# A change to a kernel

A Trainium2 kernel in raw Bass for eight cores. Each change is traced through the code before it is run; then its result is given, and at the end why.

## The inputs

From the reference program:

~~~python
D_MODEL = 1024
BATCH = 16
SEQ = 256
DEPTH = 1
DEC_BATCH = 8
DEC_SEQ = 1024
PAST_LEN = 512
GRID_W = 64
N_DIFF_HEADS = 6
DIFF_HEAD_DIM = 64
DIFF_V_DIM = 2 * DIFF_HEAD_DIM
N_FOURIER_HEADS = 4
FOURIER_HEAD_DIM = 64
D_FOURIER = N_FOURIER_HEADS * FOURIER_HEAD_DIM
D_ATTN = N_DIFF_HEADS * DIFF_V_DIM
D_MIX = D_FOURIER + D_ATTN
D_QK = N_DIFF_HEADS * 2 * DIFF_HEAD_DIM
D_IN = D_FOURIER + 2 * D_QK + D_ATTN
D_FF = 2816
CONV_W = 3
ROPE_THETA = 10000.0
EPS = 1e-6
Q_BLOCK = 128
def setup_inputs(seed: int = 0) -> dict:
    key = jax.random.key(seed)
    ks = jax.random.split(key, 26)
    f32 = jnp.float32
    def nrm(k, shape, s):
        return jax.random.normal(k, shape, f32) * s
    return {
        'x_prompt': nrm(ks[0], (BATCH, SEQ, D_MODEL), 1.0),
        'x_sample': nrm(ks[1], (DEC_BATCH, DEC_SEQ, D_MODEL), 1.0),
        'cache_k': nrm(ks[2], (DEC_BATCH, DEPTH, N_DIFF_HEADS, PAST_LEN, 2, DIFF_HEAD_DIM), 1.0),
        'cache_v': nrm(ks[3], (DEC_BATCH, DEPTH, N_DIFF_HEADS, PAST_LEN, DIFF_V_DIM), 1.0),
        'c': nrm(ks[4], (DEC_BATCH, D_MODEL), 1.0),
        'c_ctx': nrm(ks[5], (D_MODEL,), 1.0),
        'norm1_g': 1.0 + nrm(ks[6], (DEPTH, D_MODEL), 0.02),
        'norm2_g': 1.0 + nrm(ks[7], (DEPTH, D_MODEL), 0.02),
        'w_ada': nrm(ks[8], (DEPTH, D_MODEL, 6 * D_MODEL), 0.5 * D_MODEL ** -0.5),
        'b_ada': nrm(ks[9], (DEPTH, 6 * D_MODEL), 0.02),
        'w_in': nrm(ks[10], (DEPTH, D_MODEL, D_IN), D_MODEL ** -0.5),
        'q_norm_g': 1.0 + nrm(ks[11], (DEPTH, DIFF_HEAD_DIM), 0.02),
        'k_norm_g': 1.0 + nrm(ks[12], (DEPTH, DIFF_HEAD_DIM), 0.02),
        'lam_q1': nrm(ks[13], (DEPTH, DIFF_HEAD_DIM), 0.1),
        'lam_k1': nrm(ks[14], (DEPTH, DIFF_HEAD_DIM), 0.1),
        'lam_q2': nrm(ks[15], (DEPTH, DIFF_HEAD_DIM), 0.1),
        'lam_k2': nrm(ks[16], (DEPTH, DIFF_HEAD_DIM), 0.1),
        'subln_g': 1.0 + nrm(ks[17], (DEPTH, DIFF_V_DIM), 0.02),
        'w_out': nrm(ks[18], (DEPTH, D_MIX, D_MODEL), D_MIX ** -0.5),
        'w_gate': nrm(ks[19], (DEPTH, D_MODEL, D_FF), D_MODEL ** -0.5),
        'w_up': nrm(ks[20], (DEPTH, D_MODEL, D_FF), D_MODEL ** -0.5),
        'conv_w': nrm(ks[21], (DEPTH, CONV_W, D_FF), CONV_W ** -0.5),
        'conv_b': nrm(ks[22], (DEPTH, D_FF), 0.02),
        'w_down': nrm(ks[23], (DEPTH, D_FF, D_MODEL), D_FF ** -0.5),
    }
~~~

## The kernel

This version passes the check below. Parts that the changes do not touch are left out, as marked.

~~~python
import numpy as np
import ml_dtypes
import concourse.bass as bass
import concourse.mybir as mybir
from concourse.bass_utils import run_bass_kernel_spmd
from contextlib import ExitStack
F32 = mybir.dt.float32
BF16 = mybir.dt.bfloat16
AF = mybir.ActivationFunctionType
ALU = mybir.AluOpType
D = 1024
H = 6
DFF = 2816
NFC = DFF // 128
EPS = 1e-6
LAM_INIT = 0.8 - 0.6 * 1.0
NCORES = 8
NTOK = 1536
NV = 171
V_BADA, V_N1, V_N2, V_CS, V_CC, V_CW, V_CB, V_QG, V_KG, V_SG = 0, 48, 56, 64, 72, 80, 146, 168, 169, 170
def build_nc():
    nc = bass.Bass("TRN2", target_bir_lowering=False)
    def din(name, shape, dt=F32):
        return nc.dram_tensor(name, list(shape), dt, kind="ExternalInput").ap()
    def dout(name, shape, dt=F32):
        return nc.dram_tensor(name, list(shape), dt, kind="ExternalOutput").ap()
# ... lines 27 to 36 left out
    w_down = din("w_down", [8, 128, NFC, 128])
    c_bf = din("c_bf", [128, 4, 128], BF16)
    c_rope = din("c_rope", [128, 2, 1024])
    c_dftc = din("c_dftc", [128, 256], BF16)
    c_dfts = din("c_dfts", [128, 8, 2048], BF16)
    c_dftp = din("c_dftp", [128, 2, 512], BF16)
    yT = dout("yT", [128, 3, 8, 512])
    nkT = dout("nkT", [128, H, 512])
    nv = dout("nv", [2, H, 256, 128])
    es = ExitStack()
    with es:
        def sb(name, shape, dt=F32):
            return es.enter_context(nc.sbuf_tensor(name, list(shape), dt))
        def sem(name):
            return es.enter_context(nc.semaphore(name))
        ps_all = es.enter_context(nc.psum_tensor("ps_all", [128, 4096], F32))
        def bank(i, n=512, off=0):
            return ps_all[:, i * 512 + off: i * 512 + off + n]
        vec = sb("vec", [128, NV])
        cbf = sb("cbf", [128, 4, 128], BF16)
# ... lines 57 to 62 left out
        lamb = sb("lamb", [128, 256])
        epsc = sb("epsc", [128, 1])
        tmp16 = sb("tmp16", [128, 3, 16])
        dftc = sb("dftc", [128, 256], BF16)[:]
        dftp = sb("dftp", [128, 2, 512], BF16)[:]
        lamjunk = sb("lamjunk", [128, 128])
        R0 = 73728
        ARENA_BYTES = R0 + 129024
        arena = sb("arena", [128, ARENA_BYTES // 4])
        def carve(off, shape, dt=F32):
            n = 1
            for s_ in shape[1:]:
                n *= s_
            if dt == F32:
                assert off + 4 * n <= ARENA_BYTES
                ap = arena[:, off // 4: off // 4 + n]
            else:
                assert off + 2 * n <= ARENA_BYTES
                ap = arena[:, off // 4: off // 4 + n // 2].bitcast(BF16)
            if len(shape) == 3:
                ap = ap.rearrange("p (a b) -> p a b", a=shape[1])
            elif len(shape) == 4:
                ap = ap.rearrange("p (a b c) -> p a b c", a=shape[1], b=shape[2])
            return ap
        x = [carve(b * 16384, [128, 8, 512]) for b in range(3)]
        hT = carve(49152, [128, 8, NTOK], BF16)
        mixT = hT
# ... lines 90 to 94 left out
        V_own = carve(R0, [128, 12, 768], BF16)
        qT = carve(R0 + 18432, [128, 6, NTOK], BF16)
        kT_own = carve(R0 + 36864, [128, 6, NTOK], BF16)
        xfT = carve(R0 + 55296, [128, 2, NTOK], BF16)
        win_slots = [carve(R0 + 61440 + i * 8192, [128, 8, 512], BF16) for i in range(3)]
        sq_r = [carve(R0 + 86016 + i * 1024, [128, 512], BF16) for i in range(2)]
        qnb_r = [carve(R0 + 88064 + i * 1024, [128, 512], BF16) for i in range(2)]
# ... lines 102 to 107 left out
        kst_r = [carve(R0 + 118784 + i * 2048, [128, 512]) for i in range(2)]
        kT_cache = carve(R0 + 122880, [128, 6, 512], BF16)
        V_cache = carve(R0 + 61440, [128, 4, 768], BF16)
        dfts = carve(R0 + 67584, [128, 8, 2048], BF16)
        u_tok = carve(R0 + 100352, [128, 12, 512], BF16)
        E_r = [carve(R0 + 67584 + i * 2048, [128, 2, 512], BF16) for i in range(3)]
        o3 = R0 + 73728
        zcS = [carve(o3 + i * 2048, [128, 512]) for i in range(2)]; o3 += 4096
# ... lines 116 to 120 left out
        NPS = 3
# ... lines 122 to 130 left out
        NGU = 6
# ... lines 132 to 146 left out
        d_rope, d_dftc, d_dftp, d_dfts, d_vc, d_wout, d_ck = [
            sem("d_" + n) for n in ("rope", "dftc", "dftp", "dfts", "vc", "wout", "ck")]
# ... lines 149 to 166 left out
        pj_mm = sem("pj_mm")
        xf_cp = sem("xf_cp")
# ... lines 169 to 176 left out
        t2_ok = sem("t2_ok")
        qk_ok = sem("qk_ok")
        kc_ok = sem("kc_ok")
        v_mm = sem("v_mm")
# ... lines 181 to 184 left out
        fu_eva = sem("fu_eva")
        fu_evd = sem("fu_evd")
        f2_mm = sem("f2_mm")
        f2_eva = sem("f2_eva")
        f2_evd = sem("f2_evd")
        qk_mm = sem("qk_mm")
        e_ok = sem("e_ok")
        av_mm = sem("av_mm")
        ab_a = sem("ab_a")
# ... lines 194 to 222 left out
        units = []
# ... lines 224 to 227 left out
        NU = len(units)
        def q_unit(i):
            return units[i][1:] if 0 <= i < NU and units[i][0] == "q" else None
        def rope_no(u):
            return sum(1 for x_ in range(6, u) if order[x_][1] < 2)
        def rope_before(u):
            last = [x_ for x_ in range(6, u - 1) if order[x_][1] < 2 and x_ % 2 == u % 2]
            return rope_no(last[-1]) + 1 if last else 0
        def kp_no(u):
            return sum(1 for x_ in range(6, u) if order[x_][1] == 2 and order[x_][0] >= 8)
        def last_unit(g):
            return max(u for u in range(42) if order[u][0] // 4 == g)
# ... lines 240 to 242 left out
        for gi, (hh, q0, nq, p_) in enumerate(groups):
# ... lines 244 to 246 left out
        NA = len(aun)
# ... lines 248 to 274 left out
        def means_before(t, banks):
            done = [x[1] for u in range(max(0, t - 2)) for x in fin_at[u] if x[0] == "c1" and mean_bank[x[1]] in banks]
            return max(done) + 1 if done else 0
        def fin_bufs(g):
            if groups[g][2] == 256:
                s_ = g % NPS
                return zcP[0][s_], zcP[1][s_], ocP[0][s_], ocP[1][s_], ofP[s_], osqP[s_], olnP[s_]
            return zcS[0], zcS[1], ocS[0], ocS[1], ofS, osqS, olnS
        def oz_banks(g):
            if groups[g][2] == 256:
                bO, bZ = (4, 5) if g % 2 == 0 else (6, 7)
                return bank(bO, 256, 0), bank(bO, 256, 256), bank(bZ, 256, 0), bank(bZ, 256, 256)
            return bank(4), bank(5), bank(6), bank(7)
        def k_tile(g, ti):
            hh, q0, nq, p_ = groups[g]
            j = 8 + 2 * p_ + ti if nq == 256 else ti
            if nq == 512 and ti >= 8:
                return kT_cache[:, hh, (ti - 8) * 128:(ti - 7) * 128]
            return kT_own[:, hh, j * 128:(j + 1) * 128]
        def v_tile(g, ti):
            hh, q0, nq, p_ = groups[g]
            j = 8 + 2 * p_ + ti if nq == 256 else ti
            if nq == 512 and ti >= 8:
                return V_cache[:, ti - 8, hh * 128:(hh + 1) * 128]
            return V_own[:, j, hh * 128:(hh + 1) * 128]
        f2 = [(fc, [8 + 2 * p_, 9 + 2 * p_], dftp, 256, 1024 + 256 * p_, 0, 256) for p_ in range(2) for fc in range(2)] \
            + [(fc, list(range(8)), dfts, 1024, 0, c0, 512) for fc in range(2) for c0 in (0, 512)]
        def ffn_bank(f, i):
            return (6 * f + i) % 8
        def taps(ap, a, e):
            return ap[:, 1024:1536].rearrange("p (s t) -> p s t", s=2)[:, :, a:e]
        def pe_program(h):
            def ada_part(j, slots, landed, done, bk):
                for qq in range(4):
                    h.wait_ge(landed[qq], done)
                    for c2 in range(2):
                        c = 2 * qq + c2
                        for k in range(8):
                            ins = h.matmul(bank(bk, 2, 2 * c), slots[qq][:, k, c2 * 128:(c2 + 1) * 128], sT[:, k, :], start=(k == 0), stop=(k == 7))
                    ins.then_inc(ada_mm, 1)
            def sumsq1(b):
                h.wait_ge(sq1_ok, 2 * b + 2)
                for k in range(8):
                    ins = h.matmul(bank(b), ones_bf, sq1[:, k, :], start=(k == 0), stop=(k == 7))
                ins.then_inc(ss1_mm, 1)
            h.wait_ge(d_cbf, 16)
            h.wait_ge(s_pre, 3)
# ... lines 322 to 326 left out
            for t in range(NU + 4):
                d = q_unit(t - 4)
                if d and d[0] >= 2 and d[1] < 2:
# ... lines 330 to 332 left out
                    if w > 0:
                        h.wait_ge(t2_ok, w)
                    h.matmul(bank(5), perm, qnb_r[u % 2], start=True, stop=True).then_inc(rot_mm, 1)
                c_ = q_unit(t - 2)
                if c_ and c_[0] >= 2:
# ... lines 338 to 340 left out
                    if v >= 2:
                        h.wait_ge(ln_ok, v - 1)
                    h.matmul(bank(3 + u % 2), blk64, sq_r[u % 2], start=True, stop=True).then_inc(ms_mm, 1)
                if t >= NU:
                    continue
                step = units[t]
                if step[0] == "q":
# ... lines 348 to 354 left out
                    if 3 <= u < 9:
                        h.wait_ge(xf_cp, u - 2)
                    if u >= 9:
                        h.wait_ge(qn_ok, u - 8)
                    for k in range(8):
                        ins = h.matmul(bank(u % 3), win_slots[g % 3][:, k, mc * 128:(mc + 1) * 128], hT[:, k, b * 512:(b + 1) * 512],
                                       start=(k == 0), stop=(k == 7))
                    ins.then_inc(pj_mm, 1)
                else:
                    j = step[1]
# ... lines 365 to 368 left out
            for i in range(12):
# ... lines 370 to 379 left out
                for k in range(8):
                    ins = h.matmul(bank(B7), hT[:, k, i * 128:(i + 1) * 128], win_slots[1][:, k, :], start=(k == 0), stop=(k == 7))
                ins.then_inc(v_mm, 1)
            h.wait_ge(d_dftc, 16)
            h.wait_ge(xf_cp, 6)
            h.wait_ge(qn_ok, 36)
            for i in range(12):
                if i == 3:
                    h.wait_ge(v_eva, 12)
                    h.wait_ge(v_evd, 12)
                if i >= 4 and i % 2 == 0:
                    h.wait_ge(fu_eva, i // 2 - 1)
                if i >= 4 and i % 2 == 1:
                    h.wait_ge(fu_evd, i // 2 - 1)
                for fc in range(2):
                    ins = h.matmul(bank(i % 4, 256, fc * 256), xfT[:, fc, i * 128:(i + 1) * 128], dftc, start=True, stop=True)
                ins.then_inc(fu_mm, 1)
            h.wait_ge(fu_eva, 6)
            h.wait_ge(fu_evd, 6)
            h.wait_ge(d_dftp, 16)
            for n, (fc, tiles, table, ns, tok0, c0, ncol) in enumerate(f2):
                if n == 4:
                    h.wait_ge(d_dfts, 16)
                if n >= 4 and n % 2 == 0:
                    h.wait_ge(f2_evd, n // 2 - 1)
                if n >= 4 and n % 2 == 1:
                    h.wait_ge(f2_eva, n // 2 - 1)
                idx = 0
                for jl, j in enumerate(tiles):
                    for cs in range(2):
                        ins = h.matmul(bank(n % 4, ncol), u_tok[:, j, fc * 256 + cs * 128: fc * 256 + cs * 128 + 128],
                                       table[:, jl, cs * ns + c0: cs * ns + c0 + ncol], start=(idx == 0), stop=(idx == 2 * len(tiles) - 1))
                        idx += 1
                ins.then_inc(f2_mm, 1)
            def mean_of(g, u):
                nq = groups[g][2]
                h.wait_ge(f_sq, g + 1)
                if mean_bank[g] < 4:
                    h.wait_ge(e_ok, min(u + 2, NA))
                else:
                    h.wait_ge(ab_d, aun[u][0])
                    if g > 0:
                        h.wait_ge(f_ln, g)
                h.matmul(bank(mean_bank[g], nq), mean128, fin_bufs(g)[5], start=True, stop=True).then_inc(f_mm, 1)
            h.wait_ge(qk_ok, 24)
            h.wait_ge(kc_ok, 6)
            h.wait_ge(d_ck, 16)
            h.wait_ge(f2_eva, 4)
            h.wait_ge(f2_evd, 4)
            h.wait_ge(v_cast, 4)
            for t in range(NA + 2):
                if t < NA:
# ... lines 432 to 440 left out
                    h.matmul(bank(pr[0], nq), kt[0:64, :], qT[0:64, hh, q0:q0 + nq], start=True, stop=True)
                    h.matmul(bank(pr[1], nq), kt[64:128, :], qT[64:128, hh, q0:q0 + nq], start=True, stop=True).then_inc(qk_mm, 1)
                u = t - 2
                if u < 0:
# ... lines 445 to 460 left out
                E = E_r[u % 3]
# ... lines 462 to 478 left out
            def sumsq2(j):
                h.wait_ge(sq2_ok, j + 1)
                if j % 8 == 0 and j >= 16:
                    h.wait_ge(ln2_ok, j // 8 - 1)
                h.matmul(bank(4 + (j // 8) % 2), ones_bf, sq2[j % 3], start=(j % 8 == 0), stop=(j % 8 == 7)).then_inc(ss2_mm, 1)
# ... lines 484 to 513 left out
            def up_block(f, b):
                if f == 0:
                    h.wait_ge(ln2_ok, 2 if b < 2 else 3)
                elif b == 2:
                    h.wait_ge(uT_ok, 3 * (f - 1) + 1)
                for k in range(8):
                    ins = h.matmul(bank(ffn_bank(f, 3 + b)), wu_r[f % NGU][:, k, :], hT[:, k, b * 512:(b + 1) * 512], start=(k == 0), stop=(k == 7))
                ins.then_inc(u_mm, 1)
# ... lines 522 to 547 left out
        def down_bank(j):
            return (6 * NFC + j) % 8
        def act_program(h):
# ... lines 551 to 554 left out
            def rstd_of(b):
                h.wait_ge(ss1_mm, b + 1)
                h.activation(out=rstd1[b], in_=bank(b), func=AF.Ln, scale=1.0 / D, bias=epsc[:]).then_inc(ln1_ok, 1)
                h.wait_ge(ln1_ok, b + 1)
                h.activation(out=rstd1[b], in_=rstd1[b], func=AF.Exp, scale=-0.5).then_inc(rs1_ok, 1)
            def h_odd(b):
                cnd = 0 if b < 2 else 1
                h.wait_ge(xn_ok, b + 1)
                if b == 0:
                    h.wait_ge(s_G, 1)
                    h.wait_ge(ada_ev, 2)
                for k in range(5, 8):
                    h.activation(out=hT[:, k, b * 512:(b + 1) * 512], in_=xn[b][:, k, :], func=AF.Identity,
                                 scale=G1[:, k, cnd:cnd + 1], bias=mods[:, 0, k, cnd:cnd + 1]).then_inc(h_a, 1)
# ... lines 569 to 579 left out
            for t in range(NU + 4):
# ... lines 581 to 592 left out
                if s_:
                    m, b, u = s_
                    h.wait_ge(pj_mm, u + 1)
                    if m < 2:
                        h.activation(out=xfT[:, m, b * 512:(b + 1) * 512], in_=bank(u % 3), func=AF.Copy).then_inc(xf_cp, 1)
                    else:
                        v = u - 6
                        if v >= 2:
                            h.wait_ge(ms_mm, v - 1)
                        h.activation(out=sq_r[u % 2], in_=bank(u % 3), func=AF.Square).then_inc(sq_ok, 1)
                if c_ and c_[0] >= 2:
                    m, b, u = c_
                    if b < 2:
                        h.wait_ge(qn_ok, u - 5)
                        if rope_before(u) > 0:
                            h.wait_ge(rot_mm, rope_before(u))
                        h.activation(out=qnb_r[u % 2], in_=qn_r[u % 2], func=AF.Copy).then_inc(cast_ok, 1)
                    elif m >= 8:
                        h.wait_ge(qn_ok, u - 5)
                        h.activation(out=kT_own[:, m - 8, 1024:1536], in_=kst_r[(m - 8) % 2], func=AF.Copy).then_inc(kc_ok, 1)
            for i in range(12):
                B6 = 6 if i % 2 == 0 else 3
                h.wait_ge(v_mm, i + 1)
                if i < 8:
                    h.activation(out=V_own[:, i, 0:256], in_=bank(B6, 256), func=AF.Copy).then_inc(v_eva, 1)
                else:
                    if i >= 10:
                        h.wait_ge(v_cast, i - 9)
                        h.wait_ge(d_nv[i % 2], 16)
                    h.activation(out=vst_r[i % 2][:, 0:256], in_=bank(B6, 256), func=AF.Copy).then_inc(v_eva, 1)
            h.wait_ge(v_cast, 4)
            h.wait_ge(qk_ok, 24)
            for i in range(0, 12, 2):
                h.wait_ge(fu_mm, i + 1)
                h.activation(out=u_tok[:, i, :], in_=bank(i % 4), func=AF.Copy).then_inc(fu_eva, 1)
            for n, (fc, tiles, table, ns, tok0, c0, ncol) in enumerate(f2):
                if n % 2 == 1:
                    h.wait_ge(f2_mm, n + 1)
                    h.activation(out=mixT[:, fc, tok0 + c0: tok0 + c0 + ncol], in_=bank(n % 4, ncol), func=AF.Copy).then_inc(f2_eva, 1)
            def fin(what, g):
                nq = groups[g][2]
                Z0, Z1, O0, O1, OF, OSQ, OLN = fin_bufs(g)
                if what == "c1":
                    h.wait_ge(f_of, g + 1)
                    h.activation(out=OSQ, in_=OF, func=AF.Square).then_inc(f_sq, 1)
                else:
                    h.wait_ge(f_mm, g + 1)
                    h.activation(out=OLN, in_=bank(mean_bank[g], nq), func=AF.Ln, bias=epsc[:]).then_inc(f_ln, 1)
                    h.wait_ge(f_ln, g + 1)
                    h.activation(out=OLN, in_=OLN, func=AF.Exp, scale=-0.5).then_inc(f_rs, 1)
            for t in range(NA + 2):
                b_ = t - 1
                if 0 <= b_ < NA:
# ... lines 646 to 648 left out
                    E = E_r[b_ % 3]
# ... lines 650 to 660 left out
                if last:
                    Z0, Z1, O0, O1, OF, OSQ, OLN = fin_bufs(g)
                    bO0, bO1, bZ0, bZ1 = oz_banks(g)
                    h.wait_ge(av_mm, u + 1)
                    if nq == 256:
                        if g == 0:
                            h.wait_ge(f2_mm, 8)
                        if g >= NPS:
                            h.wait_ge(f_of, g - NPS + 1)
                        h.activation(out=Z0, in_=bZ0, func=AF.Ln).then_inc(fzl, 1)
# ... lines 671 to 675 left out
                    else:
                        if g >= 13:
                            h.wait_ge(f_of, g)
                        h.activation(out=Z1, in_=bZ1, func=AF.Ln).then_inc(fzl, 1)
                        h.activation(out=O0, in_=bO0, func=AF.Copy).then_inc(ab_a, 1)
                        h.wait_ge(fzl, g + 1)
                        h.activation(out=Z1, in_=Z1, func=AF.Exp, scale=-1.0).then_inc(fz, 1)
# ... lines 683 to 686 left out
            def norm2(b):
                cnd = 0 if b < 2 else 1
                h.wait_ge(ss2_mm, 8 * b + 8)
                if b == 2:
                    h.wait_ge(xn2_ok, 8)
                h.activation(out=rstd2[b % 2], in_=bank(4 + b % 2), func=AF.Ln, scale=1.0 / D, bias=epsc[:]).then_inc(ln2_ok, 1)
                h.wait_ge(ln2_ok, b + 1)
                h.activation(out=rstd2[b % 2], in_=rstd2[b % 2], func=AF.Exp, scale=-0.5).then_inc(rs2_ok, 1)
            def h2_odd(b, k):
                cnd = 0 if b < 2 else 1
                h.wait_ge(xn2_ok, 8 * b + k + 1)
                h.activation(out=hT[:, k, b * 512:(b + 1) * 512], in_=xn2[k % 2], func=AF.Identity,
                             scale=G2[:, k, cnd:cnd + 1], bias=mods[:, 3, k, cnd:cnd + 1]).then_inc(h2_a, 1)
# ... lines 700 to 725 left out
        def dve_program(h):
# ... lines 727 to 739 left out
            h.wait_ge(s_pre, 4)
            h.tensor_reduce(out=lam_t[:, 0:2], in_=lamjunk[:].rearrange("p (a b) -> p a b", a=2), axis=mybir.AxisListType.X, op=ALU.add).then_inc(s_pre, 1)
            h.wait_ge(s_cexp, 2)
            h.tensor_tensor(out=lam_t[:, 4:5], in0=lam_t[:, 2:3], in1=lam_t[:, 3:4], op=ALU.subtract).then_inc(s_pre, 1)
            h.wait_ge(s_pre, 6)
            h.tensor_scalar(out=lam_t[:, 5:6], in0=lam_t[:, 4:5], scalar1=LAM_INIT, scalar2=-1.0, op0=ALU.add, op1=ALU.mult).then_inc(s_pre, 1)
            h.tensor_scalar(out=lam_t[:, 6:7], in0=vec[:, V_SG:V_SG + 1], scalar1=1.0 - LAM_INIT, scalar2=None, op0=ALU.mult).then_inc(s_pre, 1)
            def ada_mods(g, j):
                h.wait_ge(ada_mm, 4 * g + 4)
                bk = (6, 7)[g] if g < 2 else 6 + j % 2
                h.tensor_tensor(out=mods[:, j, :, :], in0=bank(bk, 16).rearrange("p (c t) -> p c t", t=2),
                                in1=vec[:, V_BADA + j * 8:V_BADA + j * 8 + 8].unsqueeze(2).to_broadcast([128, 8, 2]), op=ALU.add).then_inc(ada_ev, 1)
            def scale_of(Gm, j, vcol, evicted):
                h.wait_ge(ada_ev, evicted)
                h.scalar_tensor_tensor(out=Gm[:], in0=mods[:, j, :, :], scalar=1.0, in1=vec[:, vcol:vcol + 8].unsqueeze(2).to_broadcast([128, 8, 2]),
                                       op0=ALU.add, op1=ALU.mult).then_inc(s_G, 1)
            def xn_of(b):
                h.wait_ge(rs1_ok, b + 1)
                h.tensor_tensor(out=xn[b], in0=x[b], in1=rstd1[b].unsqueeze(1).to_broadcast([128, 8, 512]), op=ALU.mult).then_inc(xn_ok, 1)
            def h_even(b):
                cnd = 0 if b < 2 else 1
                h.wait_ge(xn_ok, b + 1)
                for k in range(5):
                    h.tensor_scalar(out=hT[:, k, b * 512:(b + 1) * 512], in0=xn[b][:, k, :], scalar1=G1[:, k, cnd:cnd + 1],
                                    scalar2=mods[:, 0, k, cnd:cnd + 1], op0=ALU.mult, op1=ALU.add).then_inc(h_d, 1)
            xn_of(0)
            ada_mods(0, 1)
# ... lines 767 to 772 left out
            h_even(1)
            xn_of(2)
            h_even(2)
            h.wait_ge(d_rope, 16)
            for t in range(NU + 4):
                d = q_unit(t - 4)
                if d and d[0] >= 2 and d[1] < 2:
# ... lines 780 to 785 left out
                    h.wait_ge(t1_ok, w + 1)
                    h.tensor_tensor(out=qn_r[r], in0=bank(5), in1=sinT[:, b * 512:(b + 1) * 512], op=ALU.mult).then_inc(t2_ok, 1)
                    h.wait_ge(t2_ok, w + 1)
                    h.tensor_tensor(out=dst[:, hh, b * 512:(b + 1) * 512], in0=t1_r[r], in1=qn_r[r], op=ALU.add).then_inc(qk_ok, 1)
                c_ = q_unit(t - 2)
                if c_ and c_[0] >= 2:
# ... lines 792 to 802 left out
                    else:
                        w = rope_no(u)
                        if rope_before(u) > 0:
                            h.wait_ge(qk_ok, rope_before(u))
                        h.scalar_tensor_tensor(out=qn_r[r], in0=bank(u % 3), scalar=gcol, in1=ln_r[r], op0=ALU.mult, op1=ALU.mult).then_inc(qn_ok, 1)
                        h.wait_ge(qn_ok, u - 5)
                        h.tensor_tensor(out=t1_r[r], in0=qn_r[r], in1=cosT[:, b * 512:(b + 1) * 512], op=ALU.mult).then_inc(t1_ok, 1)
                if t < NU and units[t][0] == "ada":
                    ada_mods(units[t][1], units[t][1])
            for i in range(12):
                B7 = 7 if i % 2 == 0 else 4
                h.wait_ge(v_mm, i + 1)
                if i < 8:
                    h.tensor_copy(out=V_own[:, i, 256:768], in_=bank(B7)).then_inc(v_evd, 1)
# ... lines 817 to 822 left out
                    h.wait_ge(v_eva, i + 1)
                    h.tensor_copy(out=V_own[:, i, :], in_=vst).then_inc(v_cast, 1)
            scale_of(G2, 4, V_N2, 6)
            for i in range(1, 12, 2):
                h.wait_ge(fu_mm, i + 1)
                h.tensor_copy(out=u_tok[:, i, :], in_=bank(i % 4)).then_inc(fu_evd, 1)
            for n, (fc, tiles, table, ns, tok0, c0, ncol) in enumerate(f2):
                if n % 2 == 0:
                    h.wait_ge(f2_mm, n + 1)
                    h.tensor_copy(out=mixT[:, fc, tok0 + c0: tok0 + c0 + ncol], in_=bank(n % 4, ncol)).then_inc(f2_evd, 1)
            def fin2(g):
                hh, q0, nq, p_ = groups[g]
                OF, OSQ, OLN = fin_bufs(g)[4:]
                h.wait_ge(f_rs, g + 1)
                h.scalar_tensor_tensor(out=mixT[:, 2 + hh, q0:q0 + nq], in0=OF, scalar=sgs, in1=OLN, op0=ALU.mult, op1=ALU.mult).then_inc(f_ok, 1)
            def own(n):
                h.wait_ge(fo, n)
            n_fo = 0
            n_fz = 0
            for u in range(NA):
                g, ti, first, last = aun[u]
                nq = groups[g][2]
                if last:
# ... lines 846 to 855 left out
                    else:
# ... lines 857 to 868 left out
                        own(n_fo)
                    h.scalar_tensor_tensor(out=OF, in0=O1, scalar=neglam, in1=O0, op0=ALU.mult, op1=ALU.add).then_inc(f_of, 1)
                for what, g2 in fin_at[u]:
                    if what == "c2":
# ... lines 873 to 901 left out
            for f in range(NFC):
# ... lines 903 to 913 left out
                h.wait_ge(cv_ok, 4 * f + 2)
                h.scalar_tensor_tensor(out=taps(t1, 0, 255), in0=gp[:, :, 1:256], scalar=w2, in1=taps(t1, 0, 255), op0=ALU.mult, op1=ALU.add).then_inc(cv_ok, 1)
                h.wait_ge(si_ok, f + 1)
                for b in range(3):
                    h.wait_ge(u_mm, 3 * f + b + 1)
                    h.tensor_tensor(out=uT[:, f, b * 512:(b + 1) * 512], in0=t1[:, b * 512:(b + 1) * 512], in1=bank(ffn_bank(f, 3 + b)), op=ALU.mult).then_inc(uT_ok, 1)
            for j in range(24):
# ... lines 921 to 923 left out
                h.scalar_tensor_tensor(out=x[b][:, d_, :], in0=bank(down_bank(j)), scalar=mods[:, 5, d_, cnd:cnd + 1], in1=x[b][:, d_, :],
                                       op0=ALU.mult, op1=ALU.add).then_inc(y_ok, 1)
        def pool_program(h):
            def load_wa1(j):
                for qq in range(4):
                    if j == 2:
                        h.wait_ge(ada_mm, qq + 1)
                    else:
                        h.wait_ge(ada_mm, 4 * j - 4 + qq + 1)
                    h.dma_start(out=wa1[qq], in_=w_ada[4 * j + qq]).then_inc(d_wa1[qq], 16)
            def load_win(g):
                if g >= 3:
                    h.wait_ge(pj_mm, last_unit(g - 3) + 1)
                h.dma_start(out=win_slots[g % 3], in_=w_in[g]).then_inc(d_win[g % 3], 16)
            for qq in range(4):
# ... lines 939 to 951 left out
            h.dma_start(out=kT_cache, in_=ck).then_inc(d_ck, 16)
            h.wait_ge(v_mm, 12)
            h.dma_start(out=V_cache, in_=cv).then_inc(d_vc, 16)
            h.wait_ge(f2_mm, 8)
            h.wait_ge(d_nv[0], 32)
            h.wait_ge(d_nv[1], 32)
            h.wait_ge(v_cast, 4)
# ... lines 959 to 962 left out
            def load_gu(f):
                if f >= NGU:
                    h.wait_ge(u_mm, 3 * (f - NGU) + 3)
                h.dma_start(out=wg_r[f % NGU], in_=w_gate[f]).then_inc(d_gu[f % NGU], 16)
                h.dma_start(out=wu_r[f % NGU], in_=w_up[f]).then_inc(d_gu[f % NGU], 16)
# ... lines 968 to 981 left out
        def sp_program(h):
            h.dma_start(out=vec[:], in_=vecT).then_inc(d_vec, 16)
            h.dma_start(out=cbf[:], in_=c_bf).then_inc(d_cbf, 16)
            h.dma_start(out=lamb[:], in_=lamv.partition_broadcast(128)).then_inc(d_lamb, 16)
            h.dma_start(out=x[0], in_=xT[:, 0]).then_inc(d_x[0], 16)
# ... lines 987 to 990 left out
            h.wait_ge(h_a, 9)
            h.dma_start(out=ropeT, in_=c_rope).then_inc(d_rope, 16)
            h.dma_start(out=dftc, in_=c_dftc).then_inc(d_dftc, 16)
            h.dma_start(out=dftp, in_=c_dftp).then_inc(d_dftp, 16)
            for hh in range(H):
                h.wait_ge(qn_ok, kst_unit(hh) - 5)
                h.dma_start(out=nkT[:, hh, :], in_=kst_r[hh % 2]).then_inc(d_nk[hh % 2], 16)
            for ti in range(4):
                pi, tt = ti // 2, ti % 2
                h.wait_ge(v_eva, 9 + ti)
                h.wait_ge(v_evd, 9 + ti)
                h.dma_start(out=nv[pi, :, tt * 128:(tt + 1) * 128, :].rearrange("h s d -> s h d"),
                            in_=vst_r[ti % 2].rearrange("p (h d) -> p h d", d=128)).then_inc(d_nv[ti % 2], 16)
            h.wait_ge(v_mm, 12)
            h.wait_ge(qk_ok, 24)
            h.dma_start(out=dfts, in_=c_dfts).then_inc(d_dfts, 16)
            for j in range(24):
                d_, b = j // 3, j % 3
                h.wait_ge(y_ok, j + 1)
# ... lines 1010 to 1015 left out
        def kst_unit(hh):
            return order.index((8 + hh, 2))
# ... lines 1018 to 1023 left out
def _consts():
    bf = ml_dtypes.bfloat16
# ... lines 1026 to 1036 left out
    cbf = np.stack([blk, ones, mean, perm], 1).astype(bf)
# ... lines 1038 to 1041 left out
    half = d // 32
# ... lines 1043 to 1048 left out
    rope = np.stack([cosT, sinT], 1).astype(np.float32)
    dd = np.arange(64)
    a = 2 * np.pi * np.outer(dd, dd) / 64
    C = np.zeros((128, 128)); Sn = np.zeros((128, 128))
    for hh in range(2):
        C[hh * 64:(hh + 1) * 64, hh * 64:(hh + 1) * 64] = np.cos(a)
        Sn[hh * 64:(hh + 1) * 64, hh * 64:(hh + 1) * 64] = np.sin(a)
    dftc = np.concatenate([C, Sn], 1).astype(bf)
    def posdft(n):
        tt = np.arange(n)
        aa = 2 * np.pi * ((np.outer(tt, tt)) % n) / n
        sc = 1.0 / np.sqrt(n * 64.0)
        m = np.concatenate([np.cos(aa) * sc, -np.sin(aa) * sc], 1)
        return m.reshape(n // 128, 128, 2 * n).transpose(1, 0, 2).astype(bf)
    return dict(c_bf=cbf, c_rope=rope, c_dftc=dftc, c_dfts=posdft(1024), c_dftp=posdft(256))
_CACHE = {}
def _in_maps(inp):
    f = lambda a: np.ascontiguousarray(np.asarray(a, dtype=np.float32))
    cs = _consts()
    shared = dict(cs)
    def chunks(w, cols):
        w = np.asarray(w, np.float32)
        return np.ascontiguousarray(w.reshape(w.shape[0] // 128, 128, w.shape[1] // cols, cols).transpose(2, 1, 0, 3))
    shared["w_ada"] = chunks(inp["w_ada"][0], 256)
    shared["w_in"] = chunks(inp["w_in"][0], 512)
    shared["w_out"] = chunks(inp["w_out"][0], D)[0]
    shared["w_gate"] = chunks(inp["w_gate"][0], 128)
    shared["w_up"] = chunks(inp["w_up"][0], 128)
    shared["w_down"] = chunks(inp["w_down"][0], 128)
    shared["lamv"] = f(np.concatenate([inp["lam_q1"][0], inp["lam_k1"][0], inp["lam_q2"][0], inp["lam_k2"][0]])).reshape(1, 256)
    def col(v, n):
        return np.asarray(v, np.float32).reshape(n, 128).T
    maps = []
    for i in range(NCORES):
        vt = np.zeros((128, NV), np.float32)
        vt[:, V_BADA:V_BADA + 48] = col(inp["b_ada"][0], 48)
        vt[:, V_N1:V_N1 + 8] = col(inp["norm1_g"][0], 8)
        vt[:, V_N2:V_N2 + 8] = col(inp["norm2_g"][0], 8)
        vt[:, V_CS:V_CS + 8] = col(inp["c"][i], 8)
        vt[:, V_CC:V_CC + 8] = col(inp["c_ctx"], 8)
        vt[:, V_CW:V_CW + 66] = col(np.asarray(inp["conv_w"][0]).reshape(-1), 66)
        vt[:, V_CB:V_CB + 22] = col(inp["conv_b"][0], 22)
        vt[:, V_QG] = np.tile(np.asarray(inp["q_norm_g"][0], np.float32), 2)
        vt[:, V_KG] = np.tile(np.asarray(inp["k_norm_g"][0], np.float32), 2)
        vt[:, V_SG] = np.asarray(inp["subln_g"][0], np.float32)
        m = dict(shared)
        m["vecT"] = vt
        x = np.concatenate([inp["x_sample"][i], inp["x_prompt"][2 * i], inp["x_prompt"][2 * i + 1]], 0)
        m["xT"] = f(np.asarray(x).reshape(3, 512, 8, 128).transpose(3, 0, 2, 1))
        m["ck"] = f(np.asarray(inp["cache_k"][i, 0]).reshape(H, 512, 128).transpose(2, 0, 1))
        m["cv"] = f(np.asarray(inp["cache_v"][i, 0]).reshape(H, 4, 128, 128).transpose(2, 1, 0, 3).reshape(128, 4, 768))
        maps.append(m)
    return maps
# ... lines 1102 to 1115 left out
~~~

## The check

Each version is built for the chip and then run in the instruction-level simulator with its race detector on. The run must end, and the outputs must be finite and agree with the reference within bounds. A version can fail by a data race, a semaphore race, a deadlock, NaN or inf, wrong values, a read of memory that it has not written, or a refusal by the build. The simulator fills memory that was never written with NaN and refuses most reads of bytes that still belong to an earlier tile.

## Change 1, to the kernel above

~~~diff
--- before.py
+++ after.py
@@ -37,8 +37,8 @@
     w_down = din("w_down", [8, 128, NFC, 128])
     c_bf = din("c_bf", [128, 4, 128], BF16)
     c_rope = din("c_rope", [128, 2, 1024])
-    c_dftc = din("c_dftc", [128, 256], BF16)
-    c_dfts = din("c_dfts", [128, 8, 2048], BF16)
+    c_dftc = din("c_dftc", [128, 770], BF16)
+    c_dfts = din("c_dfts", [128, 4, 1024], BF16)
     c_dftp = din("c_dftp", [128, 2, 512], BF16)
     yT = dout("yT", [128, 3, 8, 512])
     nkT = dout("nkT", [128, H, 512])
@@ -63,7 +63,9 @@
         lamb = sb("lamb", [128, 256])
         epsc = sb("epsc", [128, 1])
         tmp16 = sb("tmp16", [128, 3, 16])
-        dftc = sb("dftc", [128, 256], BF16)[:]
+        dftc = sb("dftc", [128, 770], BF16)[:]
+        xh = sb("xh", [128, 2], BF16)[:]
+        uh = sb("uh", [1, 256], BF16)[:]
         dftp = sb("dftp", [128, 2, 512], BF16)[:]
         lamjunk = sb("lamjunk", [128, 128])
         R0 = 73728
@@ -95,7 +97,9 @@
         V_own = carve(R0, [128, 12, 768], BF16)
         qT = carve(R0 + 18432, [128, 6, NTOK], BF16)
         kT_own = carve(R0 + 36864, [128, 6, NTOK], BF16)
-        xfT = carve(R0 + 55296, [128, 2, NTOK], BF16)
+        eo = carve(R0 + 55296, [128, 2, 2, 512], BF16)
+        xp = carve(R0 + 59392, [128, 2, 512], BF16)
+        xf32 = carve(R0 + 36864, [128, 2, 1024])
         win_slots = [carve(R0 + 61440 + i * 8192, [128, 8, 512], BF16) for i in range(3)]
         sq_r = [carve(R0 + 86016 + i * 1024, [128, 512], BF16) for i in range(2)]
         qnb_r = [carve(R0 + 88064 + i * 1024, [128, 512], BF16) for i in range(2)]
@@ -108,8 +112,9 @@
         kst_r = [carve(R0 + 118784 + i * 2048, [128, 512]) for i in range(2)]
         kT_cache = carve(R0 + 122880, [128, 6, 512], BF16)
         V_cache = carve(R0 + 61440, [128, 4, 768], BF16)
-        dfts = carve(R0 + 67584, [128, 8, 2048], BF16)
-        u_tok = carve(R0 + 100352, [128, 12, 512], BF16)
+        dfts = carve(R0 + 77824, [128, 4, 1024], BF16)
+        u_tok = carve(R0 + 100352, [128, 8, 512], BF16)
+        bS = [carve(R0 + 108544 + i * 2048, [128, 512]) for i in range(2)]
         E_r = [carve(R0 + 67584 + i * 2048, [128, 2, 512], BF16) for i in range(3)]
         o3 = R0 + 73728
         zcS = [carve(o3 + i * 2048, [128, 512]) for i in range(2)]; o3 += 4096
@@ -187,6 +192,13 @@
         f2_mm = sem("f2_mm")
         f2_eva = sem("f2_eva")
         f2_evd = sem("f2_evd")
+        eo_ok = sem("eo_ok")
+        uh_mm = sem("uh_mm")
+        uh_ok = sem("uh_ok")
+        fs_mm = sem("fs_mm")
+        fs_b = sem("fs_b")
+        fs_t = sem("fs_t")
+        fs_ok = sem("fs_ok")
         qk_mm = sem("qk_mm")
         e_ok = sem("e_ok")
         av_mm = sem("av_mm")
@@ -297,8 +309,7 @@
             if nq == 512 and ti >= 8:
                 return V_cache[:, ti - 8, hh * 128:(hh + 1) * 128]
             return V_own[:, j, hh * 128:(hh + 1) * 128]
-        f2 = [(fc, [8 + 2 * p_, 9 + 2 * p_], dftp, 256, 1024 + 256 * p_, 0, 256) for p_ in range(2) for fc in range(2)] \
-            + [(fc, list(range(8)), dfts, 1024, 0, c0, 512) for fc in range(2) for c0 in (0, 512)]
+        f2 = [(fc, p_) for p_ in range(2) for fc in range(2)]
         def ffn_bank(f, i):
             return (6 * f + i) % 8
         def taps(ap, a, e):
@@ -382,8 +393,13 @@
                 ins.then_inc(v_mm, 1)
             h.wait_ge(d_dftc, 16)
             h.wait_ge(xf_cp, 6)
+            h.wait_ge(eo_ok, 7)
             h.wait_ge(qn_ok, 36)
-            for i in range(12):
+            h.wait_ge(t2_ok, 24)
+            for fc in range(2):
+                ins = h.matmul(ps_all[0:1, 5 * 512 + fc * 128:5 * 512 + fc * 128 + 128], xh[:, fc:fc + 1], dftc[:, 0:128], start=True, stop=True)
+            ins.then_inc(uh_mm, 1)
+            for i in range(8):
                 if i == 3:
                     h.wait_ge(v_eva, 12)
                     h.wait_ge(v_evd, 12)
@@ -392,24 +408,31 @@
                 if i >= 4 and i % 2 == 1:
                     h.wait_ge(fu_evd, i // 2 - 1)
                 for fc in range(2):
-                    ins = h.matmul(bank(i % 4, 256, fc * 256), xfT[:, fc, i * 128:(i + 1) * 128], dftc, start=True, stop=True)
+                    if i < 4:
+                        for cs in range(2):
+                            ins = h.matmul(bank(i % 4, 128, fc * 256 + cs * 128), eo[:, fc, cs, i * 128:(i + 1) * 128], dftc[:, cs * 128:(cs + 1) * 128], start=True, stop=True)
+                    else:
+                        ins = h.matmul(bank(i % 4, 256, fc * 256), xp[:, fc, (i - 4) * 128:(i - 3) * 128], dftc[:, 0:256], start=True, stop=True)
                 ins.then_inc(fu_mm, 1)
-            h.wait_ge(fu_eva, 6)
-            h.wait_ge(fu_evd, 6)
+            h.wait_ge(fu_eva, 4)
+            h.wait_ge(fu_evd, 4)
+            h.wait_ge(uh_ok, 1)
+            h.wait_ge(d_dfts, 16)
+            for fc in range(2):
+                for i in range(4):
+                    h.matmul(bank(4 + fc), u_tok[:, i, fc * 256:fc * 256 + 128], dfts[:, i, 0:512], start=(i == 0), stop=False)
+                h.matmul(bank(4 + fc), uh[0:1, fc * 128:fc * 128 + 128], dftc[0:1, 256:768], start=False, stop=True)
+                for i in range(4):
+                    h.matmul(bank(6 + fc, 511, 1), u_tok[:, i, fc * 256 + 128:fc * 256 + 256], dfts[:, i, 513:1024], start=(i == 0), stop=(i == 3))
+                for i in range(4):
+                    h.matmul(bank(6 + fc, 1, 0), u_tok[:, i, fc * 256:fc * 256 + 128], dftc[:, 768:769], start=False, stop=False, skip_group_check=True)
+                h.matmul(bank(6 + fc, 1, 0), uh[0:1, fc * 128:fc * 128 + 128], dftc[0:1, 256:257], start=False, stop=True, skip_group_check=True).then_inc(fs_mm, 1)
             h.wait_ge(d_dftp, 16)
-            for n, (fc, tiles, table, ns, tok0, c0, ncol) in enumerate(f2):
-                if n == 4:
-                    h.wait_ge(d_dfts, 16)
-                if n >= 4 and n % 2 == 0:
-                    h.wait_ge(f2_evd, n // 2 - 1)
-                if n >= 4 and n % 2 == 1:
-                    h.wait_ge(f2_eva, n // 2 - 1)
-                idx = 0
-                for jl, j in enumerate(tiles):
+            for n, (fc, p_) in enumerate(f2):
+                for jl in range(2):
                     for cs in range(2):
-                        ins = h.matmul(bank(n % 4, ncol), u_tok[:, j, fc * 256 + cs * 128: fc * 256 + cs * 128 + 128],
-                                       table[:, jl, cs * ns + c0: cs * ns + c0 + ncol], start=(idx == 0), stop=(idx == 2 * len(tiles) - 1))
-                        idx += 1
+                        ins = h.matmul(bank(n % 4, 256), u_tok[:, 4 + 2 * p_ + jl, fc * 256 + cs * 128: fc * 256 + cs * 128 + 128],
+                                       dftp[:, jl, cs * 256: cs * 256 + 256], start=(jl == 0 and cs == 0), stop=(jl == 1 and cs == 1))
                 ins.then_inc(f2_mm, 1)
             def mean_of(g, u):
                 nq = groups[g][2]
@@ -424,8 +447,10 @@
             h.wait_ge(qk_ok, 24)
             h.wait_ge(kc_ok, 6)
             h.wait_ge(d_ck, 16)
-            h.wait_ge(f2_eva, 4)
-            h.wait_ge(f2_evd, 4)
+            h.wait_ge(f2_eva, 2)
+            h.wait_ge(f2_evd, 2)
+            h.wait_ge(fs_t, 2)
+            h.wait_ge(fs_ok, 6)
             h.wait_ge(v_cast, 4)
             for t in range(NA + 2):
                 if t < NA:
@@ -594,7 +619,8 @@
                     m, b, u = s_
                     h.wait_ge(pj_mm, u + 1)
                     if m < 2:
-                        h.activation(out=xfT[:, m, b * 512:(b + 1) * 512], in_=bank(u % 3), func=AF.Copy).then_inc(xf_cp, 1)
+                        xdst = xp[:, m, :] if b == 2 else xf32[:, m, b * 512:(b + 1) * 512]
+                        h.activation(out=xdst, in_=bank(u % 3), func=AF.Copy).then_inc(xf_cp, 1)
                     else:
                         v = u - 6
                         if v >= 2:
@@ -622,13 +648,19 @@
                     h.activation(out=vst_r[i % 2][:, 0:256], in_=bank(B6, 256), func=AF.Copy).then_inc(v_eva, 1)
             h.wait_ge(v_cast, 4)
             h.wait_ge(qk_ok, 24)
-            for i in range(0, 12, 2):
+            h.wait_ge(uh_mm, 1)
+            h.activation(out=uh, in_=ps_all[0:1, 5 * 512:5 * 512 + 256], func=AF.Copy).then_inc(uh_ok, 1)
+            for i in range(0, 8, 2):
                 h.wait_ge(fu_mm, i + 1)
                 h.activation(out=u_tok[:, i, :], in_=bank(i % 4), func=AF.Copy).then_inc(fu_eva, 1)
-            for n, (fc, tiles, table, ns, tok0, c0, ncol) in enumerate(f2):
+            for fc in range(2):
+                h.wait_ge(fs_mm, fc + 1)
+                h.activation(out=bS[fc], in_=bank(6 + fc), func=AF.Copy).then_inc(fs_b, 1)
+                h.activation(out=mixT[:, fc, 512:513], in_=bank(6 + fc, 1), func=AF.Copy).then_inc(fs_t, 1)
+            for n, (fc, p_) in enumerate(f2):
                 if n % 2 == 1:
                     h.wait_ge(f2_mm, n + 1)
-                    h.activation(out=mixT[:, fc, tok0 + c0: tok0 + c0 + ncol], in_=bank(n % 4, ncol), func=AF.Copy).then_inc(f2_eva, 1)
+                    h.activation(out=mixT[:, fc, 1024 + 256 * p_:1280 + 256 * p_], in_=bank(n % 4, 256), func=AF.Copy).then_inc(f2_eva, 1)
             def fin(what, g):
                 nq = groups[g][2]
                 Z0, Z1, O0, O1, OF, OSQ, OLN = fin_bufs(g)
@@ -664,7 +696,7 @@
                     h.wait_ge(av_mm, u + 1)
                     if nq == 256:
                         if g == 0:
-                            h.wait_ge(f2_mm, 8)
+                            h.wait_ge(f2_mm, 4)
                         if g >= NPS:
                             h.wait_ge(f_of, g - NPS + 1)
                         h.activation(out=Z0, in_=bZ0, func=AF.Ln).then_inc(fzl, 1)
@@ -773,6 +805,14 @@
             h_even(1)
             xn_of(2)
             h_even(2)
+            def fold():
+                h.wait_ge(xf_cp, 4)
+                h.tensor_copy(out=xh.unsqueeze(2), in_=xf32[:, :, 512:513]).then_inc(eo_ok, 1)
+                for cs in range(2):
+                    h.tensor_copy(out=eo[:, :, cs, 0:1], in_=xf32[:, :, 0:1]).then_inc(eo_ok, 1)
+                for fc in range(2):
+                    h.tensor_tensor(out=eo[:, fc, 0, 1:512], in0=xf32[:, fc, 1:512], in1=xf32[:, fc, 1023:512:-1], op=ALU.add).then_inc(eo_ok, 1)
+                    h.tensor_tensor(out=eo[:, fc, 1, 1:512], in0=xf32[:, fc, 1:512], in1=xf32[:, fc, 1023:512:-1], op=ALU.subtract).then_inc(eo_ok, 1)
             h.wait_ge(d_rope, 16)
             for t in range(NU + 4):
                 d = q_unit(t - 4)
@@ -807,6 +847,8 @@
                         h.scalar_tensor_tensor(out=qn_r[r], in0=bank(u % 3), scalar=gcol, in1=ln_r[r], op0=ALU.mult, op1=ALU.mult).then_inc(qn_ok, 1)
                         h.wait_ge(qn_ok, u - 5)
                         h.tensor_tensor(out=t1_r[r], in0=qn_r[r], in1=cosT[:, b * 512:(b + 1) * 512], op=ALU.mult).then_inc(t1_ok, 1)
+                if t < NU and units[t][0] == "ada" and units[t][1] == 2:
+                    fold()
                 if t < NU and units[t][0] == "ada":
                     ada_mods(units[t][1], units[t][1])
             for i in range(12):
@@ -823,13 +865,18 @@
                     h.wait_ge(v_eva, i + 1)
                     h.tensor_copy(out=V_own[:, i, :], in_=vst).then_inc(v_cast, 1)
             scale_of(G2, 4, V_N2, 6)
-            for i in range(1, 12, 2):
+            for i in range(1, 8, 2):
                 h.wait_ge(fu_mm, i + 1)
                 h.tensor_copy(out=u_tok[:, i, :], in_=bank(i % 4)).then_inc(fu_evd, 1)
-            for n, (fc, tiles, table, ns, tok0, c0, ncol) in enumerate(f2):
+            for fc in range(2):
+                h.wait_ge(fs_b, fc + 1)
+                h.tensor_copy(out=mixT[:, fc, 0:1], in_=bank(4 + fc, 1)).then_inc(fs_ok, 1)
+                h.tensor_tensor(out=mixT[:, fc, 1:512], in0=bank(4 + fc, 511, 1), in1=bS[fc][:, 1:512], op=ALU.add).then_inc(fs_ok, 1)
+                h.tensor_tensor(out=mixT[:, fc, 1023:512:-1], in0=bank(4 + fc, 511, 1), in1=bS[fc][:, 1:512], op=ALU.subtract).then_inc(fs_ok, 1)
+            for n, (fc, p_) in enumerate(f2):
                 if n % 2 == 0:
                     h.wait_ge(f2_mm, n + 1)
-                    h.tensor_copy(out=mixT[:, fc, tok0 + c0: tok0 + c0 + ncol], in_=bank(n % 4, ncol)).then_inc(f2_evd, 1)
+                    h.tensor_copy(out=mixT[:, fc, 1024 + 256 * p_:1280 + 256 * p_], in_=bank(n % 4, 256)).then_inc(f2_evd, 1)
             def fin2(g):
                 hh, q0, nq, p_ = groups[g]
                 OF, OSQ, OLN = fin_bufs(g)[4:]
@@ -952,7 +999,8 @@
             h.dma_start(out=kT_cache, in_=ck).then_inc(d_ck, 16)
             h.wait_ge(v_mm, 12)
             h.dma_start(out=V_cache, in_=cv).then_inc(d_vc, 16)
-            h.wait_ge(f2_mm, 8)
+            h.wait_ge(f2_mm, 4)
+            h.wait_ge(fs_ok, 6)
             h.wait_ge(d_nv[0], 32)
             h.wait_ge(d_nv[1], 32)
             h.wait_ge(v_cast, 4)
@@ -995,15 +1043,14 @@
             for hh in range(H):
                 h.wait_ge(qn_ok, kst_unit(hh) - 5)
                 h.dma_start(out=nkT[:, hh, :], in_=kst_r[hh % 2]).then_inc(d_nk[hh % 2], 16)
+            h.wait_ge(pj_mm, last_unit(2) + 1)
+            h.dma_start(out=dfts, in_=c_dfts).then_inc(d_dfts, 16)
             for ti in range(4):
                 pi, tt = ti // 2, ti % 2
                 h.wait_ge(v_eva, 9 + ti)
                 h.wait_ge(v_evd, 9 + ti)
                 h.dma_start(out=nv[pi, :, tt * 128:(tt + 1) * 128, :].rearrange("h s d -> s h d"),
                             in_=vst_r[ti % 2].rearrange("p (h d) -> p h d", d=128)).then_inc(d_nv[ti % 2], 16)
-            h.wait_ge(v_mm, 12)
-            h.wait_ge(qk_ok, 24)
-            h.dma_start(out=dfts, in_=c_dfts).then_inc(d_dfts, 16)
             for j in range(24):
                 d_, b = j // 3, j % 3
                 h.wait_ge(y_ok, j + 1)
@@ -1053,14 +1100,20 @@
     for hh in range(2):
         C[hh * 64:(hh + 1) * 64, hh * 64:(hh + 1) * 64] = np.cos(a)
         Sn[hh * 64:(hh + 1) * 64, hh * 64:(hh + 1) * 64] = np.sin(a)
-    dftc = np.concatenate([C, Sn], 1).astype(bf)
+    alt = np.where(np.arange(512) % 2 == 0, 1.0, -1.0) / 256.0
+    rows = np.concatenate([np.tile(alt, (128, 1)), alt[:128, None], np.zeros((128, 1))], 1)
+    dftc = np.concatenate([C, Sn, rows], 1).astype(bf)
+    tt = np.arange(512)
+    aa = 2 * np.pi * (np.outer(tt, tt) % 1024) / 1024
+    half = np.concatenate([np.cos(aa), -np.sin(aa)], 1) / 256.0
+    dfts = half.reshape(4, 128, 1024).transpose(1, 0, 2).astype(bf)
     def posdft(n):
         tt = np.arange(n)
         aa = 2 * np.pi * ((np.outer(tt, tt)) % n) / n
         sc = 1.0 / np.sqrt(n * 64.0)
         m = np.concatenate([np.cos(aa) * sc, -np.sin(aa) * sc], 1)
         return m.reshape(n // 128, 128, 2 * n).transpose(1, 0, 2).astype(bf)
-    return dict(c_bf=cbf, c_rope=rope, c_dftc=dftc, c_dfts=posdft(1024), c_dftp=posdft(256))
+    return dict(c_bf=cbf, c_rope=rope, c_dftc=dftc, c_dfts=dfts, c_dftp=posdft(256))
 _CACHE = {}
 def _in_maps(inp):
     f = lambda a: np.ascontiguousarray(np.asarray(a, dtype=np.float32))
~~~

### Trace

1. The diff, in order.
   - `c_dftc` grows to 770 columns and `c_dfts` shrinks to [128,4,1024].
   - `dftc` grows; `xh` [128,2] and `uh` [1,256] are new.
   - `xfT` gives way to `eo`, `xp` and `xf32` (over `kT_own`).
   - `dfts` moves to R0+77824, `u_tok` drops to 8 tiles, `bS` is new at R0+108544.
   - Seven semaphores are new. `f2` now holds only the four prompt items.
   - PE: `uh` matmuls in bank 5, eight `fu` tiles, the folded transform in banks 4 to 7, prompt items in banks 0 to 3, new final waits.
   - ACT: `xdst`, `uh`, `bS` and column 512; `f2_mm` 8 becomes 4.
   - DVE: `fold()`, and three writes per fc into `mixT`.
   - Pool and SP: changed waits, and an earlier `dfts` load.
   - Host: new tables.

2. Space. `eo` is 4096 bytes, 55296 to 59392. `xp` is 2048, ending at 61440 where the win slots begin. `xf32` is 8192, 36864 to 45056. `dfts` is 8192, 77824 to 86016, exactly win slot 2. `u_tok` ends at 108544 and `bS` at 112640, the old end of `u_tok`. The arena is 202752 bytes. The printed small tensors give 684+1024+1024+4+192+1540+4+512+2048+512 = 7544, so 210296 of about 212992, with a few small tensors left out. Growth is 1544 bytes; the printed sum fits.

3. Does the mathematics hold? For t = 1..511 the slice `1023:512:-1` gives 1023..513, which is 1024−t, 511 elements. `eo` column 0 holds x[0]; in the sine half its factor is sin 0 = 0. Token 512 adds (-1)^s, supplied by `uh` times `dftc[0:1, 256:768]`. The scale 1/256 equals 1/sqrt(1024·64). `dfts[:, i, 513:1024]` is −sin for s = 1..511. Output s is cos plus that term, and output 1024−s is cos minus it, written to 1023..513. Output 0 is cosine column 0. Output 512 is the sum of e[t](-1)^t; column 768 holds `alt[:128]`, correct for every i because 128 is even, and `dftc[0:1,256:257]` is +1/256. Every token 0..1023 is written once.

4. Does column 0 of bank 6+fc start clean, given `start=False`? The sine group opens with `start=True` at offset 1. The Trainium skill's PSUM page states that the first flag clears written bits over the whole 2 KiB bank in the quadrants written, and M is 128, so all four quadrants. The sine matmuls set bits only in columns 1..511. The first column-0 matmul therefore overwrites, and the next four add. The sine group's later matmuls carry no start flag, and no start flag follows in that bank. This depends on the clear happening before, which program order gives.

5. Bank 5 and bank 4. `uh` writes bank 5 after `t2_ok` 24, which is 12 chunks times 2 blocks, so DVE has done its last rotation read. PE reuses bank 5 for fc=1 after `uh_ok` 1, ACT's evacuation. Bank 4's last V read is covered by `v_evd` 12, and banks 3 and 6 by `v_eva` 12, both waited at i=3.

6. `fu` counts. i=4 waits `fu_eva` 1 and i=5 `fu_evd` 1; i=6 and 7 wait 2. ACT handles 0,2,4,6 and DVE 1,3,5,7, so four each, matching the waits of 4. Tiles 4..7 take `xp` columns 0..511, and `4 + 2 * p_ + jl` reads them back.

7. Can the new chain block? PE passes `uh_mm`, ACT raises `uh_ok`, then ACT evacuates its `fu` tiles. `fs_mm` needs `d_dfts`, loaded by SP after projection group 2 and ahead of the nv stores. `fs_b` follows `fs_mm`, and DVE follows `fs_b`. The four `f2` items wait on nobody after `fu` is evacuated. `fs_t` reaches 2, `fs_ok` 6, and `f2_eva` and `f2_evd` 2 each. `eo_ok` reaches 1+2+4 = 7. No cycle appears.

8. Does dropping `v_mm` 12 and `qk_ok` 24 before the `dfts` load lose a guard? There are 2560/512 = 5 weight groups. Slot 2 serves only g=2, since groups 3 and 4 use slots 0 and 1. `last_unit(2) + 1` counts every `pj_mm` reading slot 2. The old table spilled over more buffers; the new one stays in the slot.

9. `xf32` over `kT_own`. ACT writes it at the four sample units among projection units 0..5; DVE reads it in `fold`. Is `xf_cp` 4 enough if the four sample units are not the first four? The order is not printed. If DVE has already waited on a mean-square result of u≥6, that came after a Square that ACT issued behind all six copies, so the reads are ordered if ada 2 sits past those first units. The later `kT_own` writes are DVE's own, behind its own wait on a `t2_ok` raised after `fold`, or ACT's after a `qn_ok` that DVE raises; both are safe if ada 2 precedes the key units. The position of ada 2 is left out.

10. Who held R0+36864 before? `xn`, `sq1` and the ada slots are in left-out lines, so an overlap there cannot be judged. The printed lines show no reader of these bytes besides `kT_own`.

11. Evacuation and reuse. ACT reads bank 6+fc while DVE reads 4+fc, and PE moves to the other fc or to banks 0 to 3, so no bank is shared at once. Attention waits for `fs_t` 2 and `fs_ok` 6 before using banks 4 to 7. `bS` is read before `fs_ok` 6, which Pool also awaits before its next loads. `f2_mm` 4 follows every `dfts` read in PE order, so ACT's first write there is safe.

12. Operands. K=1 matmuls start at partition 0. `xh[:, fc:fc+1]` gives a one-row output. Each DVE add takes one PSUM input and one SBUF input, within the Trainium skill's limit of one PSUM tensor. The reversed slices step −1, an element step along the partition; whether the builder's slicing accepts it is not shown, though the skill's VectorE page names a step of −1 as ordinary. PSUM writes come only from TensorE in fp32. `mixT` overwrites `hT` only after the V matmuls.

13. Weighing. No fault follows from the printed lines. The riskiest new access is `xf32` lying on `kT_own`, closed by DVE's wait on its own `t2_ok` and by `h.wait_ge(qn_ok, u - 5)` on ACT, provided ada 2 precedes the key units. The column-0 accumulation closes by the bank-wide clear. The forecast is a pass, with residual doubt about left-out early aliases.

Verdict before the run: it passes the check (chance of passing: 77 in 100).

### Result

The version passed the check. It also gave the right result on a Trainium2 chip.

## Why change 1 passed

A near version failed with a data race:

~~~text
PsumBankConflict: PSUM bank conflict (core 0): DVE READ(ps_all) and the earlier Activation READ(ps_all) both use PSUM bank 4, partitions 0-31, and nothing orders them: the earlier instruction is Activation instruction #186 and engine DVE is only synchronized with Activation instructions through #185.
Prior Instruction I-5698 : ACT Activation out=[dt.bfloat16@arena_set+24576:[[101376, 128], [1, 1]]] in=[dt.float32@ps_all_set+2048:[[4096, 128], [1, 1]], 0, 1, 0] func=ActivationFunctionType.Copy  update:S[fs_t]++1
[cut]
~~~

From that version to this one:

~~~diff
--- before.py
+++ after.py
@@ -450,6 +450,6 @@
             h.wait_ge(f2_eva, 2)
             h.wait_ge(f2_evd, 2)
-            h.wait_ge(fs_t, 4)
-            h.wait_ge(fs_ok, 4)
+            h.wait_ge(fs_t, 2)
+            h.wait_ge(fs_ok, 6)
             h.wait_ge(v_cast, 4)
             for t in range(NA + 2):
@@ -657,5 +657,4 @@
                 h.wait_ge(fs_mm, fc + 1)
                 h.activation(out=bS[fc], in_=bank(6 + fc), func=AF.Copy).then_inc(fs_b, 1)
-                h.activation(out=mixT[:, fc, 0:1], in_=bank(4 + fc, 1), func=AF.Copy).then_inc(fs_t, 1)
                 h.activation(out=mixT[:, fc, 512:513], in_=bank(6 + fc, 1), func=AF.Copy).then_inc(fs_t, 1)
             for n, (fc, p_) in enumerate(f2):
@@ -872,4 +871,5 @@
             for fc in range(2):
                 h.wait_ge(fs_b, fc + 1)
+                h.tensor_copy(out=mixT[:, fc, 0:1], in_=bank(4 + fc, 1)).then_inc(fs_ok, 1)
                 h.tensor_tensor(out=mixT[:, fc, 1:512], in0=bank(4 + fc, 511, 1), in1=bS[fc][:, 1:512], op=ALU.add).then_inc(fs_ok, 1)
                 h.tensor_tensor(out=mixT[:, fc, 1023:512:-1], in0=bank(4 + fc, 511, 1), in1=bS[fc][:, 1:512], op=ALU.subtract).then_inc(fs_ok, 1)
@@ -1001,4 +1001,5 @@
             h.dma_start(out=V_cache, in_=cv).then_inc(d_vc, 16)
             h.wait_ge(f2_mm, 4)
+            h.wait_ge(fs_ok, 6)
             h.wait_ge(d_nv[0], 32)
             h.wait_ge(d_nv[1], 32)
~~~

The change could most easily have broken at the evacuation of banks 4 and 5. DVE starts on bank 4+fc after `h.wait_ge(fs_b, fc + 1)`, and `fs_b` comes from ACT's copy of bank 6+fc into `bS[fc]`. That wait follows `fs_mm`, so PE has finished both banks. It does not cover ACT instructions issued after the `bS` copy.

In the passing version the only ACT instruction left there, the copy to `mixT[:, fc, 512:513]`, reads bank 6+fc. Column 0 is taken by DVE's own `h.tensor_copy(out=mixT[:, fc, 0:1], in_=bank(4 + fc, 1))`. ACT therefore never touches bank 4 or 5 in this phase.

The near version had ACT copy `bank(4 + fc, 1)` after the `bS` copy. The message shows it: ACT #186 reads `ps_all` at offset 2048, bank 4, with `update:S[fs_t]++1`, while DVE is ordered only through #185, likely the `bS` copy.

The deciding rule is in the message and in the Trainium skill's PSUM page: two engines in one bank and quadrant collide, two reads included, even at different columns. The totals follow the move: `fs_t` reaches 2 and `fs_ok` 6. The added Pool wait on `fs_ok` orders only Pool's later instructions and has no part in this message.

The trace in hindsight. Step 11 decided it: "ACT reads bank 6+fc while DVE reads 4+fc", the separation that the near version lacked. Step 11 did not repeat the link from `fs_b` back through `fs_mm` to PE, which step 7 gives. Two sentences are too broad, without harm to the verdict. Step 12's "Each DVE add takes one PSUM input and one SBUF input" does not fit the adds in `fold()`, whose inputs both lie in `xf32` in SBUF. Step 7's "wait on nobody" passes over `h.wait_ge(d_dftp, 16)`, which stands before the four `f2` items. Step 9 rested on the unprinted unit order and step 10 on unprinted early buffers; step 2's total also left out some small tensors. Step 12 left open whether the builder takes the reversed slice. The result settles that the build accepted the space and the slice, and that the run showed no fault from the position of ada 2 or from an early alias; the chip run also gave right values.

To carry over. When evacuation of one PSUM result is split between ACT and DVE, list each engine's reads by bank and check which instruction the semaphore is attached to, since a later read by the same engine in that bank is not covered, even at another column.
